# A change to a kernel

A Trainium2 kernel in Tile for eight cores. Each change is traced through the code before it is run; then its result is given, and at the end why.

## The inputs

From the reference program:

~~~python
D_MODEL = 1024
BATCH = 1
SEQ = 1024
DEPTH = 2
N_META = 16
EXPAND = 2
D_INNER = EXPAND * D_MODEL
BLOCK = 128
ROPE_THETA = 10000.0
EPS = 1e-6
NEG_INF = -1e30
MLA_HEADS = 8
MLA_Q_RANK = 384
MLA_KV_RANK = 256
MLA_NOPE = 128
MLA_ROPE = 64
MLA_QK = MLA_NOPE + MLA_ROPE
MLA_V = 128
MLA_WIDTH = MLA_HEADS * MLA_V
SWA_HEADS = 8
SWA_KV_HEADS = 2
SWA_REP = SWA_HEADS // SWA_KV_HEADS
SWA_HEAD_DIM = 128
SWA_WINDOW = 128
SWA_WIDTH = SWA_HEADS * SWA_HEAD_DIM
SWA_KV_WIDTH = SWA_KV_HEADS * SWA_HEAD_DIM
LRU_WIDTH = D_INNER
LRU_BLOCKS = 16
LRU_BLOCK_DIM = LRU_WIDTH // LRU_BLOCKS
LRU_C = 8.0
CONV_WIDTH = 4
CONV_PAD_LEFT = 2
CONV_PAD_RIGHT = 1
EVEN_SPLITS = (MLA_Q_RANK, MLA_KV_RANK, MLA_ROPE, SWA_WIDTH, SWA_KV_WIDTH, SWA_KV_WIDTH, D_INNER)
EVEN_IN = MLA_Q_RANK + MLA_KV_RANK + MLA_ROPE + SWA_WIDTH + 2 * SWA_KV_WIDTH + D_INNER
ODD_SPLITS = (LRU_WIDTH, D_INNER)
ODD_IN = LRU_WIDTH + D_INNER
N_EVEN = (DEPTH + 1) // 2
N_ODD = DEPTH // 2
~~~

The reference program's inputs, by name, type and shape, before any split over the cores:

~~~text
x: bfloat16 [1, 1024, 1024]
meta_tokens: bfloat16 [16, 1024]
norm_g: bfloat16 [2, 1024]
even_w_in: bfloat16 [1, 1024, 4288]
mla_g_q_lat: bfloat16 [1, 384]
mla_g_kv_lat: bfloat16 [1, 256]
mla_w_uq: bfloat16 [1, 384, 8, 192]
mla_w_ukv: bfloat16 [1, 256, 8, 256]
mla_g_qn: bfloat16 [1, 192]
mla_g_kn: bfloat16 [1, 192]
swa_g_qn: bfloat16 [1, 128]
swa_g_kn: bfloat16 [1, 128]
swa_sink: bfloat16 [1, 8]
even_w_out: bfloat16 [1, 2048, 1024]
odd_w_in: bfloat16 [1, 1024, 4096]
lru_conv_w: bfloat16 [1, 4, 2048]
lru_conv_b: bfloat16 [1, 2048]
lru_w_a: bfloat16 [1, 2, 16, 128, 128]
lru_b_a: bfloat16 [1, 2, 2048]
lru_w_x: bfloat16 [1, 2, 16, 128, 128]
lru_b_x: bfloat16 [1, 2, 2048]
lru_lambda: bfloat16 [1, 2, 2048]
odd_w_out: bfloat16 [1, 2048, 1024]
~~~

## The kernel

This version passes the check below. Parts that the changes do not touch are left out, as marked.

~~~python
import numpy as np
import concourse.bass as bass
from concourse import mybir
BF = mybir.dt.bfloat16
FP = mybir.dt.float32
HF = mybir.dt.float16
ACT = mybir.ActivationFunctionType
ALU = mybir.AluOpType
AX = mybir.AxisListType
W8 = ("core_a", "core_b", "hbm")
GROUPS = [list(range(8))]
T = 1040
EPS = 1e-6
def input_shard_spec():
    return {
        "x": (None, W8, None),
        "mla_w_uq": (None, None, W8, None),
        "mla_w_ukv": (None, None, W8, None),
        "swa_sink": (None, W8),
        "lru_conv_w": (None, None, W8),
        "lru_conv_b": (None, W8),
        "lru_w_a": (None, None, W8, None, None),
        "lru_b_a": (None, None, W8),
        "lru_w_x": (None, None, W8, None, None),
        "lru_b_x": (None, None, W8),
        "lru_lambda": (None, None, W8),
    }
def _tables():
    pos = np.concatenate([np.arange(16, T), np.arange(16)]).astype(np.float32)
    def cs(dim):
        inv = (10000.0 ** (-np.arange(0, dim, 2, dtype=np.float32) / dim)).astype(np.float32)
        ang = pos[:, None] * inv[None, :]
        return np.cos(ang).astype(np.float32).T, np.sin(ang).astype(np.float32).T
    cm, sm = cs(64)
    c, s = cs(128)
    tm = np.concatenate([cm, cm, -sm, sm], 0)
    tq = np.stack([np.concatenate([c, c], 0), np.concatenate([s, -s], 0)], 1)
    big = np.concatenate([tq, tm[:, None]], 1).astype(np.float16)
    z = np.zeros((64, T), np.float32)
    tk = np.stack([np.concatenate([cm, cm, z], 0), np.concatenate([sm, -sm, z], 0)], 1)
    own = np.concatenate([tq, tk], 1)
    own = np.stack([np.concatenate([own[:, :, r * 128:r * 128 + 128], own[:, :, 1024:]], 2) for r in range(8)])
    return big, own.astype(np.float16)
def _consts():
    import ml_dtypes
    ident = np.eye(128, dtype=np.float32)
    r = np.arange(128)
    perm = np.zeros((128, 128), np.float32)
    perm[r, (r + 64) % 128] = 1
    ones = np.ones((128, 128), np.float32)
    perm64 = np.zeros((128, 64), np.float32)
    perm64[r[:64], (r[:64] + 32) % 64] = 1
    dup = np.zeros((128, 128), np.float32)
    dup[r[:64], r[:64]] = 1
    dup[r[:64], r[:64] + 64] = 1
    sel = np.zeros((128, 128), np.float32)
    sel[64] = 192.0
    sel[96] = 192.0
    hf = np.concatenate([ident, ones, perm, perm64, dup, sel], 1).astype(np.float16)
    i = r[:, None]
    j = r[None, :]
    prev = np.where(j >= i, 0.0, -1e30)
    nxt = np.where(j <= i, 0.0, -1e30)
    mm = np.where(j <= 112 + i, 0.0, -1e30)
    bf = np.concatenate([ident, ones, prev, nxt, mm], 1).astype(ml_dtypes.bfloat16)
    u = np.concatenate([hf[:, 0:256].view(np.uint16), hf[:, 384:448].view(np.uint16), bf.view(np.uint16),
                        hf[:, 256:384].view(np.uint16), hf[:, 448:].view(np.uint16)], 1)
    return u.view(ml_dtypes.bfloat16)
def kernel(tc, ins, outs):
    nc = tc.nc
    import contextlib
    te, ve, se, gp, sy = nc.tensor, nc.vector, nc.scalar, nc.gpsimd, nc.sync
    big_np, own_np = _tables()
    con_np = _consts()
    tab_d = nc.inline_tensor(big_np, name="ropetab")
    own_d = nc.inline_tensor(own_np, name="ropeown")
    con_d = nc.inline_tensor(con_np, name="consts")
    pid = nc.partition_id()
    def after(dma, ins_):
        tc.add_manual_dep(
            dma.ins, ins_.ins.name,
            mybir.DependencyInfo(mybir.DependencyClass.Sync, mybir.DependencyReason.DATA), reason="pace")
    LNEXP = "natural_log_exp_and_others"
    with contextlib.ExitStack() as es:
        cst = es.enter_context(tc.sbuf_pool(name="cst", bufs=1))
        esp = contextlib.ExitStack()
        psS = esp.enter_context(tc.tile_pool(name="psS", bufs=1, space=bass.MemoryType.PSUM))
        esa = contextlib.ExitStack()
        psA = esa.enter_context(tc.tile_pool(name="psA", bufs=1, space=bass.MemoryType.PSUM))
        def ph(shape=(128, 512), dt=FP, name="h"):
            return psA.tile(list(shape), dt, name=name, tag="h", bufs=6)
        def psw(shape, dt=FP, name="sw"):
            return psS.tile(shape, dt, name=name, tag="sw", bufs=1)
        def psm(shape, dt=FP, name="sm"):
            return psS.tile(shape, dt, name=name, tag="sm", bufs=1)
        es0 = contextlib.ExitStack()
        p0 = es0.enter_context(tc.sbuf_pool(name="p0", bufs=1))
        E = mybir.EngineType
        esm = contextlib.ExitStack()
        esm.enter_context(tc.manual_schedule(engines={E.PE, E.Activation, E.DVE}))
        R_, M_ = slice(0, 1024), slice(1024, 1040)
        se.preload_act_table_set(LNEXP)
        xt = cst.tile([128, 1024], BF, name="xt")
        xm = p0.tile([16, 1024], BF, name="xm", tag="th", bufs=2)
        xm2 = cst.tile([2, 1024], BF, name="xm2")
        con = cst.tile([128, con_np.shape[1]], BF, name="con")
        rowsg = cst.tile([16, 128], BF, name="rowsg")
        rows0 = cst.tile([32, 128], BF, name="rows0")
        rows1 = cst.tile([64, 128], BF, name="rows1")
        g0b = p0.tile([128, 1024], BF, name="g0b", tag="qraw")
        wrm = p0.tile([128, 512], BF, name="wrm", tag="warm")
        ve.memset(wrm[:], 0.0)
        ve.memset(rows0[:], 0.0)
        epsc = cst.tile([128, 1], FP, name="epsc")
        ve.memset(epsc[:], EPS)
        epsc2 = cst.tile([1, 1], FP, name="epsc2")
        gp.memset(rows1[:], 0.0)
        sy.dma_start(out=xt[:], in_=ins["x"][0])
        se.dma_start(out=xm[:], in_=ins["meta_tokens"][:, :])
        sy.dma_start(out=con[:, 0:576], in_=con_d[:, 0:576])
        se.dma_start(out=g0b[:], in_=ins["norm_g"][0:1, :].to_broadcast([128, 1024]))
        conh0 = con[:, 0:320].bitcast(HF)
        identh, onesh, perm64 = conh0[:, 0:128], conh0[:, 128:256], conh0[:, 256:320]
        identb, onesb = con[:, 320:448], con[:, 448:576]
        masks = con[:, 576:960]
        conh = con[:, 960:].bitcast(HF)
        permh, duph, selh = conh[:, 0:128], conh[:, 128:256], conh[:, 256:384]
        G1 = 8
        GQL, GKL, GKR, SGK, SGQ = 0, 3, 5, 6, 7
        GQN, GQR, GKN = 0, 1, 2
        CW, CB, BA, BX, LAM = 4, 12, 14, 18, 22
        def row0(r, src, n=1, w=128):
            se.dma_start(out=rows0[r:r + n, 0:w], in_=src)
        def row1(r, src, n=1, lo=0, hi=128):
            sy.dma_start(out=rows1[r:r + n, lo:hi], in_=src)
        w_sp = p0.tile([128, 8, 1216], BF, name="w_sp", tag="A")
        win = ins["even_w_in"][0].rearrange("(k p) e -> p k e", p=128)
        for h in range(2):
            ks_ = slice(4 * h, 4 * h + 4)
            sy.dma_start(out=w_sp[:, ks_, 0:704], in_=win[:, ks_, 0:704])
        w_q = p0.tile([128, 8, 128], BF, name="w_q")
        sy.dma_start(out=w_q[:], in_=win[:, :, bass.ds(pid * 128 + 704, 128)])
        row0(GKR, ins["mla_g_kn"][:, 128:192], 1, 64)
        row0(SGK, ins["swa_g_kn"][:, :])
        row0(SGQ, ins["swa_g_qn"][:, :])
        row0(GQL, ins["mla_g_q_lat"][0].rearrange("(k p) -> k p", p=128), 3)
        row0(GKL, ins["mla_g_kv_lat"][0].rearrange("(k p) -> k p", p=128), 2)
        town = p0.tile([128, 4, 144], HF, name="town")
        sy.dma_start(out=town[:], in_=own_d[bass.ds(pid, 1)].rearrange("o p a f -> (o p) a f"))
        wps = ph(name="wps")
        def warm(n):
            for _ in range(n):
                te.matmul(wps[:], wrm[:, 0:128], wrm[:], start=True, stop=True)
        warm(14)
        def rstd(out, in_, d, tmp):
            p = in_.shape[0]
            se.activation(tmp, in_, ACT.Ln, bias=epsc[0:p, :], scale=1.0 / d)
            se.activation(out, tmp, ACT.Exp, scale=-0.5)
        zst = p0.tile([128, 1], FP, name="zst")
        zr = p0.tile([128, 1], FP, name="zr")
        zl = p0.tile([128, 1], FP, name="zl")
        mst = p0.tile([16, 1], FP, name="mst")
        mrs = p0.tile([16, 1], FP, name="mrs")
        mls = p0.tile([16, 1], FP, name="mls")
        junk = p0.tile([128, 1024], BF, name="junk", tag="mpt", bufs=2)
        junk2 = p0.tile([16, 1024], BF, name="junk2", tag="th", bufs=2)
        se.activation(junk[:], xt[:], ACT.Square, accum_out=zst[:])
        ve.tensor_tensor(junk2[:], xm[:], xm[:], ALU.mult)
        ve.tensor_reduce(mst[:], junk2[:], AX.X, ALU.add)
        rstd(zr[:], zst[:], 1024.0, zl[:])
        rstd(mrs[:], mst[:], 1024.0, mls[:])
        zt = p0.tile([128, 1024], HF, name="zt", tag="mpt", bufs=2)
        zsend = p0.tile([128, 8, 128], HF, name="zsend")
        zc = p0.tile([128, 8, 144], HF, name="zc")
        zps = []
        for h in range(2):
            hs_ = slice(h * 512, h * 512 + 512)
            ve.scalar_tensor_tensor(zt[:, hs_], xt[:, hs_], zr[:, 0:1], g0b[:, hs_], ALU.mult, ALU.mult)
            zp = ph([128, 4, 128], HF, name="zps")
            zps.append(zp)
            for k in range(4):
                kk = 4 * h + k
                te.transpose(zp[:, k], zt[:, kk * 128:(kk + 1) * 128], identh)
        for h in range(2):
            zcopy = ve.tensor_copy(zsend[:, 4 * h:4 * h + 4], zps[h][:])
            se.copy(zc[:, 4 * h:4 * h + 4, 0:128], zps[h][:])
        warm(9)
        zall = p0.tile([128, 8, 8, 128], HF, name="zall")
        pace = p0.tile([1, 8], FP, name="pace")
        paced = []
        def nosync(a, b):
            tc.add_manual_dep(a.ins, b.ins.name,
                              mybir.DependencyInfo(mybir.DependencyClass.NoSync, mybir.DependencyReason.DATA),
                              reason="issue order")
        def gate_dma(trig):
            n = len(paced)
            m = gp.memset(pace[:, n:n + 1], 0.0)
            nosync(m, trig)
            paced.append(m)
            return m
        def coll(o, i, stream, **kw):
            with tc.collective(replica_groups=GROUPS, shared_outs=[o], sems=1, stream=stream) as cc:
                inc = cc.remote_dma_broadcast_einops(o, i, remote_sem=cc.sems[0], **kw)
                cc.wait_inc(cc.sems[0], inc, acquire=[o])
                return cc.last_trigger
        coll(zall[:], zsend[:], "s0", repeat="R p k f -> S p R k f")
        zm = p0.tile([16, 1024], HF, name="zm", tag="th", bufs=2)
        ve.scalar_tensor_tensor(zm[:], xm[:], mrs[:], g0b[0:16], ALU.mult, ALU.mult)
# ... lines 209 to 212 left out
        def ld(o, i, a=None):
            d_ = sy.dma_start(out=o, in_=i)
            after(d_, zcopy if a is None else a)
        wuq = p0.tile([128, 3, 192], BF, name="wuq")
        ld(wuq[:], ins["mla_w_uq"][0, :, 0, :].rearrange("(k p) e -> p k e", p=128))
        wukv = p0.tile([128, 2, 256], BF, name="wukv")
# ... lines 219 to 224 left out
        row1(GKN, ins["mla_g_kn"][:, 0:128])
        sy.dma_start(out=rowsg[:], in_=ins["norm_g"][:, :].rearrange("l (k p) -> (l k) p", p=128))
        row1(LAM, ins["lru_lambda"][0].rearrange("d (j p) -> (d j) p", p=128), 4)
        row1(CW, ins["lru_conv_w"][0].rearrange("t (j p) -> (t j) p", p=128), 8)
# ... lines 229 to 231 left out
        sink = p0.tile([128, 1], BF, name="sink")
        sy.dma_start(out=sink[:], in_=ins["swa_sink"][0:1, 0:1].to_broadcast([128, 1]))
        SCQ, SKV, SKP, NA = 0, 384, 640, 768
        SKS, SVS, NB = 0, 256, 512
        sndA = p0.tile([128, NA], HF, name="sndA")
        sndB = p0.tile([128, NB], HF, name="sndB")
        met = p0.tile([128, 8, 16], HF, name="met")
        kp2 = p0.tile([128, 2, 144], HF, name="kp2")
        cols0 = cst.tile([128, 32], FP, name="cols0")
# ... lines 241 to 244 left out
        for col, nb in ((0, 3), (384, 2)):
# ... lines 246 to 251 left out
            sq = p0.tile([128, nb, 144], BF, name="sq%d" % nb)
# ... lines 253 to 258 left out
        rs = p0.tile([128, 2, 144], FP, name="lrs")
        rl = p0.tile([128, 2, 144], FP, name="lrl")
        def lat_stats(i, nb, dim):
            for b in range(nb):
                te.matmul(lst[i], onesb, lps[2 * i + 1][:, b], start=b == 0, stop=b == nb - 1)
            rstd(rs[:, i], lst[i], dim, rl[:, i])
        def lat_out(i, nb, off, mb):
            lp = lps[2 * i]
            r3 = rs[:, i:i + 1]
            ve.tensor_tensor(sndA[:, off:off + nb * 128].rearrange("p (b f) -> p b f", b=nb), lp[:, :, 0:128],
                             r3[:, :, 0:128].to_broadcast([128, nb, 128]), ALU.mult)
            return ve.tensor_tensor(met[:, mb:mb + nb], lp[:, :, 128:144],
                                    r3[:, :, 128:144].to_broadcast([128, nb, 16]), ALU.mult)
        lat_stats(0, 3, 384.0)
        psq = p0.tile([64, 144], BF, name="psq")
        se.activation(psq[:], pp[:], ACT.Square)
        lat_stats(1, 2, 256.0)
        pab = p0.tile([64, 2, 144], HF, name="pab")
# ... lines 277 to 290 left out
        latA = p0.tile([128, 8, NA], HF, name="latA")
        acopy = gate_dma(coll(latA[:], sndA[:], "s1", repeat="R p f -> S p R f"))
        ld(w_sp[:, :, 704:1216], win[:, :, 1728:2240], acopy)
        tab = p0.tile([128, 3, T], HF, name="tab", tag="C")
        ld(tab[:], tab_d[:, :, :], acopy)
        w_g = p0.tile([128, 8, 2, 128], BF, name="w_g", tag="wg")
        for m in range(2):
            ld(w_g[:, :, m], win[:, :, bass.ds(pid * 128 + 2240 + 1024 * m, 128)], acopy)
        wuf = p0.tile([128, 3, 256], HF, name="wuf")
        wkf = p0.tile([128, 2, 256], HF, name="wkf")
        for k in range(2):
            gpi = gp.tensor_scalar(wkf[:, k], wukv[:, k], cols0[:, GKL + k:GKL + k + 1], 1.0, ALU.mult, ALU.mult)
            nosync(gpi, acopy)
        for k in range(3):
            gpi = gp.tensor_scalar(wuf[:, k, 0:192], wuq[:, k], cols0[:, GQL + k:GQL + k + 1], 1.0, ALU.mult, ALU.mult)
            nosync(gpi, acopy)
        gp.tensor_copy(wuf[:, :, 192:224], wuf[:, :, 160:192])
        gp.tensor_copy(wuf[:, :, 224:256], wuf[:, :, 128:160])
        sqq = p0.tile([128, T], BF, name="sqq", tag="th", bufs=2)
        qraw = p0.tile([128, T], HF, name="qraw", tag="qraw")
# ... lines 311 to 322 left out
        def qstats(out, sqs):
            ve.memset(out[:], 1.0)
            for t in range(9):
                n = 128 if t < 8 else 16
                for i, (s_, pr) in enumerate(sqs):
                    te.matmul(out[0:n, t:t + 1], s_[0:pr, t * 128:t * 128 + n], onesb[0:pr, 0:1],
                              start=i == 0, stop=i == len(sqs) - 1)
        def qscale(nsc, sc, ss, d):
            tmp = p0.tile([128, 9], FP, name="qsl", tag="qsl", bufs=2)
            rstd(sc[:], ss[:], float(d), tmp[:])
            ve.tensor_scalar(nsc[:], sc[:], -float(d) ** -0.5, None, ALU.mult)
            ve.tensor_scalar(sc[:], sc[:], float(d) ** -0.5, None, ALU.mult)
        cols = cst.tile([128, 64], FP, name="cols")
# ... lines 336 to 338 left out
        colsg = cst.tile([128, 16], FP, name="colsg")
# ... lines 340 to 343 left out
        CS = (slice(0, 512), slice(512, 1024))
        ksq = p0.tile([128, T], BF, name="ksq", tag="sqt", bufs=2)
        rkb = p0.tile([128, T], FP, name="rkb", tag="D")
        rkl = rkb
        k1T = p0.tile([128, T], HF, name="k1T")
        k2T = p0.tile([128, T], HF, name="k2T")
        q1T = p0.tile([128, T], HF, name="q1T")
        q2T = p0.tile([128, T], HF, name="q2T")
        sq1 = p0.tile([128, T], BF, name="sq1", tag="sqt", bufs=2)
        sq2 = p0.tile([128, T], BF, name="sq2", tag="th", bufs=2)
# ... lines 354 to 365 left out
        def uq(i, co, c):
            pb = ph(name="uq")
            for k in range(3):
                te.matmul(pb[:], wuf[:, k, co:co + 128],
                          latA[:, 4 * c:4 * c + 4, k * 128:k * 128 + 128], start=k == 0, stop=k == 2)
            return pb
        def uqm(i, co):
            for k in range(3):
                te.matmul(mm_[:, i], wuf[:, k, co:co + 128], met[:, k], start=k == 0, stop=k == 2)
# ... lines 375 to 406 left out
        sqk = p0.tile([128, 2, 144], BF, name="sqk")
        se.activation(sqk[:], kp[:], ACT.Square)
        kst = ph([128, 2, 144], name="kst")
        vsm = p0.tile([16, 256], HF, name="vsm")
# ... lines 411 to 414 left out
        krs = p0.tile([128, 2, 144], FP, name="krs")
        krl = p0.tile([128, 2, 144], FP, name="krl")
        rstd(krs[:], kst[:], 128.0, krl[:])
        se.copy(sndB[:, SVS:SVS + 256], np1[:])
        kn_ = p0.tile([128, 2, 144], HF, name="kn_")
        ve.scalar_tensor_tensor(kn_[:], kp[:], cols0[:, SGK:SGK + 1], krs[:], ALU.mult, ALU.mult)
        kab = p0.tile([128, 2, 2, 144], HF, name="kab")
        for q in range(2):
            ve.tensor_tensor(kab[:, q], kn_[:], town[:, q:q + 1, :].to_broadcast([128, 2, 144]), ALU.mult)
        tmg = p0.tile([128, T], HF, name="tmg")
# ... lines 425 to 437 left out
        latB = p0.tile([128, 8, NB], HF, name="latB")
        kcopy = gate_dma(coll(latB[:], sndB[:], "s2", repeat="R p f -> S p R f"))
        w0 = cst.tile([128, 16, 1024], BF, name="w0")
        w0v = ins["even_w_out"][0].rearrange("(k p) f -> p k f", p=128)
        for c in range(8):
            ld(w0[:, 2 * c:2 * c + 2], w0v[:, 2 * c:2 * c + 2], kcopy)
        w1r = cst.tile([128, 8, 4, 128], BF, name="w1r")
        w1v = ins["odd_w_in"][0].rearrange("(k p) e -> p k e", p=128)
        ld(w1r[:, :, 0:2], w1v[:, :, bass.ds(pid * 256, 256)].rearrange("p k (j f) -> p k j f", j=2), kcopy)
        ld(w1r[:, :, 2:4], w1v[:, :, bass.ds(pid * 256 + 2048, 256)].rearrange("p k (j f) -> p k j f", j=2), kcopy)
        wlr = cst.tile([128, 2, 2, 2, 128], BF, name="wlr")
        for q, nm in enumerate(("lru_w_a", "lru_w_x")):
            for d in range(2):
                ld(wlr[:, q, d], ins[nm][0, d].rearrange("j p e -> p j e"), kcopy)
        w1f = w1r.bitcast(HF) if hasattr(w1r, "bitcast") else w1r[:].bitcast(HF)
        ld(xm2[:], ins["meta_tokens"][bass.ds(pid * 2, 2), :], kcopy)
        q2p.append(uq(1, 128, 1))
        ve.tensor_tensor(q2T[:, CS[1]], q2p[1][:], tmg[:, CS[1]], ALU.mult)
# ... lines 456 to 462 left out
        qab = p0.tile([128, 2, T], HF, name="qab")
        qsT = p0.tile([128, T], HF, name="qsT", tag="qraw")
        for q in range(2):
            ve.tensor_tensor(qab[:, q], qraw[:], tab[:, q], ALU.mult)
        vv = p0.tile([128, 9, 128], HF, name="vv")
# ... lines 468 to 487 left out
        scq = p0.tile([128, 9], FP, name="scq")
        nscq = p0.tile([128, 9], FP, name="nscq")
# ... lines 490 to 492 left out
        scm = p0.tile([128, 9], FP, name="scm")
        nscm = p0.tile([128, 9], FP, name="nscm")
        qscale(nscm, scm, ssm, 192)
        spl = cst.tile([128, 4], FP, name="spl")
        ab = cst.tile([128, 4], FP, name="ab")
        bh = cst.tile([128, 8], FP, name="bh")
# ... lines 499 to 505 left out
        cdg = cst.tile([128, 8, 128], HF, name="cdg")
        for i in range(8):
            gp.tensor_scalar(cdg[:, i], identh, cols[:, CW + i:CW + i + 1], 1.0, ALU.mult, ALU.mult)
        for k in range(8):
            gp.tensor_scalar(w1f[:, k], w1r[:, k], colsg[:, G1 + k:G1 + k + 1], 1.0, ALU.mult, ALU.mult)
        pv_ = nc.vector.partition_id()
        g4 = nc.vector.snap(pv_ // 4)
        ksT = p0.tile([128, T], HF, name="ksT")
        vsw = p0.tile([128, 8, 128], HF, name="vsw")
        vsmw = p0.tile([16, 128], HF, name="vsmw")
# ... lines 516 to 519 left out
        nsink = p0.tile([128, 1], FP, name="nsink")
        ve.tensor_scalar(nsink[:], sink[:], -1.0, None, ALU.mult)
        ys = [cst.tile([128, 8, 130], BF, name="ys%d" % m) for m in range(2)]
        gs = p0.tile([128, 2, T], HF, name="gs")
        def epi_a(t0, nt, linv):
            n = 128 if t0 < 8 else 16
            dg = p0.tile([128, 4, 128], HF, name="dg", tag="dg", bufs=2)
            ve.tensor_tensor(dg[0:n, 0:nt, 0:n], identh[0:n, 0:n].unsqueeze(1).to_broadcast([n, nt, n]),
                             linv[0:n, t0:t0 + nt].unsqueeze(2).to_broadcast([n, nt, n]), ALU.mult)
            return dg
        def epi_b(t0, nt, dg, lb):
            n = 128 if t0 < 8 else 16
            te.matmul(lb[:, 0:nt * n], onesh[0:n, :], dg[0:n, 0:nt, 0:n], start=True, stop=True)
        def epi_c(m, t0, nt, o, lb):
            w = nt * (128 if t0 < 8 else 16)
            gl = p0.tile([128, 512], HF, name="gl", tag="gl", bufs=2)
            ve.scalar_tensor_tensor(gl[:, 0:w], lb[:, 0:w], 0.5, gs[:, m, t0 * 128:t0 * 128 + w], ALU.mult, ALU.mult)
            if t0 < 8:
                ve.tensor_tensor(ys[m][:, t0:t0 + nt, 0:128], o.rearrange("p (s f) -> p s f", s=nt),
                                 gl[:, 0:w].rearrange("p (s f) -> p s f", s=nt), ALU.mult)
            else:
                ve.tensor_tensor(ys[m][:, :, 128:130], o.rearrange("p (s f) -> p s f", s=8),
                                 gl[:, 0:16].rearrange("p (s f) -> p s f", s=8), ALU.mult)
        snm = p0.tile([128, 9], FP, name="snm")
        sl_ = p0.tile([128, 9], FP, name="sl_")
        ve.memset(snm[:], 0.0)
        ve.memset(sl_[:], 0.5)
        smr = p0.tile([128, 9], FP, name="smr")
        ssk = p0.tile([128, 9], FP, name="ssk")
        slv = p0.tile([128, 9], FP, name="slv")
        osb = p0.tile([128, T], FP, name="osb", tag="C")
        st = {}
        def kbs_of(t):
            if t == 8:
                return [(0, 0)], 0, 144, 128
            if 0 < t < 7:
                return [(0, t - 1), (128, t + 1), (256, t)], 0, 400, 384
            return [(128, 1 if t == 0 else 6), (256, t)], 128, 400, 384
        def swa_s(t):
# ... lines 559 to 563 left out
            if t == 8:
                te.matmul(sc[0:n, 0:128], qt, ksT[:, 0:128], start=True, stop=False)
                te.matmul(sc[0:n, 0:128], identb[0:16, 0:16], masks[0:16, 256:384], start=False, stop=True)
                te.matmul(sc[0:n, 128:144], qt, ksT[:, M_], start=True, stop=True)
            else:
                if 0 < t < 7:
                    te.matmul(sc[:, 0:256], qt,
                              ksT[:, R_].rearrange("p (b f) -> p b f", f=128)[:, t - 1:t + 2:2, :],
                              start=True, stop=False)
                    te.matmul(sc[:, 0:256], identb, masks[:, 0:256], start=False, stop=True)
                else:
                    kb = 1 if t == 0 else 6
                    mo = 128 if t == 0 else 0
                    te.matmul(sc[:, 128:256], qt, ksT[:, kb * 128:kb * 128 + 128], start=True, stop=False)
                    te.matmul(sc[:, 128:256], identb, masks[:, mo:mo + 128], start=False, stop=True)
                te.matmul(sc[:, 256:384], qt, ksT[:, tc0:tc0 + 128], start=True, stop=True)
                te.matmul(sc[:, 384:400], qt, ksT[:, M_], start=True, stop=True)
        def swa_max(t):
            n = 128 if t < 8 else 16
            _, lo, hi, _ = kbs_of(t)
            ve.tensor_reduce(smr[0:n, t:t + 1], st["sc", t][0:n, lo:hi], AX.X, ALU.max)
            ve.tensor_scalar(snm[0:n, t:t + 1], smr[0:n, t:t + 1], nscq[0:n, t:t + 1], nsink[0:n, :], ALU.mult, ALU.min)
        def swa_exp(t):
            n = 128 if t < 8 else 16
            _, lo, hi, _ = kbs_of(t)
            pt = p0.tile([128, 400], HF, name="spt", tag="spt", bufs=2)
            st["pt", t] = pt
            se.activation(pt[0:n, lo:hi], st["sc", t][0:n, lo:hi], ACT.Exp, bias=snm[0:n, t:t + 1],
                          scale=scq[0:n, t:t + 1], accum_out=sl_[0:n, t:t + 1])
        def swa_tr(t):
# ... lines 594 to 602 left out
            pts = p0.tile([128, 4, 128], HF, name="pts", tag="pts", bufs=2)
# ... lines 604 to 607 left out
        def swa_pv(t):
            n = 128 if t < 8 else 16
            kbs, _, _, _ = kbs_of(t)
            pts = st["pts", t]
            op_ = st["ptp", t][:, 4:6].rearrange("p a f -> p (a f)").bitcast(FP)
            for i, (co, kb) in enumerate(kbs):
                te.matmul(op_[:, 0:n], vsw[:, kb], pts[:, i, 0:n], start=i == 0, stop=False)
            te.matmul(op_[:, 0:n], vsmw[:], pts[0:16, 3, 0:n], start=False, stop=True)
            se.copy(osb[:, t * 128:t * 128 + n], op_[:, 0:n])
        def swa_end0():
            ve.tensor_scalar(ssk[:], snm[:], nsink[:], None, ALU.subtract)
            se.activation(ssk[:], ssk[:], ACT.Exp)
        def swa_end1():
            ve.tensor_tensor(slv[:], sl_[:], ssk[:], ALU.add)
            ve.reciprocal(slv[:], slv[:])
            st["sdg"] = epi_a(0, 4, slv), epi_a(4, 4, slv)
        def swa_end2(t0):
            nt = 4 if t0 < 8 else 1
            w = nt * (128 if t0 < 8 else 16)
            dg = st["sdg"][t0 // 4] if t0 < 8 else epi_a(8, 1, slv)
            lb = psw([128, 512], name="lbs")
            epi_b(t0, nt, dg, lb)
            epi_c(1, t0, nt, osb[:, t0 * 128:t0 * 128 + w], lb)
        sms = p0.tile([128, 9, 16], FP, name="sms")
        mxm = p0.tile([128, 9], FP, name="mxm")
        mxr = p0.tile([128, 9], FP, name="mxr")
        nmx = p0.tile([128, 9], FP, name="nmx")
        lsum = p0.tile([128, 3, 9], FP, name="lsum")
        pT = p0.tile([128, 9, T], HF, name="pT", tag="A")
        pm_all = p0.tile([128, 9, 16], HF, name="pm_all")
        ve.memset(nmx[:], 0.0)
        ve.memset(lsum[:], 0.5)
        def mla_meta():
            smm = pmid([128, 9, 16], name="smm")
            for t in range(9):
                n = 128 if t < 8 else 16
                te.matmul(smm[0:n, t], q1T[:, t * 128:t * 128 + n], k1T[:, M_], start=True, stop=False)
                te.matmul(smm[0:n, t], q2T[:, t * 128:t * 128 + n], k2T[:, M_], start=False, stop=True)
            ve.memset(sms[:], 0.0)
            ve.tensor_copy(sms[:, 0:8], smm[:, 0:8])
            ve.tensor_copy(sms[0:16, 8], smm[0:16, 8])
            ve.tensor_reduce(mxm[:], sms[:], AX.X, ALU.max)
            ve.tensor_tensor(sms[:], sms[:], scm[:].unsqueeze(2).to_broadcast([128, 9, 16]), ALU.mult)
        def mla_s(t):
            n = 128 if t < 8 else 16
            ts_ = slice(t * 128, t * 128 + n)
            sb_ = pbig("ms")
            st["sb", t] = sb_
            for c in range(2):
                te.matmul(sb_[0:n, CS[c]], q1T[:, ts_], k1T[:, CS[c]], start=True, stop=False)
            for c in range(2):
                te.matmul(sb_[0:n, CS[c]], q2T[:, ts_], k2T[:, CS[c]], start=False, stop=True)
        def mla_max(t):
            n = 128 if t < 8 else 16
            ve.tensor_reduce(mxr[0:n, t:t + 1], st["sb", t][0:n], AX.X, ALU.max)
            ve.scalar_tensor_tensor(nmx[0:n, t:t + 1], mxr[0:n, t:t + 1], mxm[0:n, t:t + 1], nscm[0:n, t:t + 1],
                                    ALU.max, ALU.mult)
        def mla_exp(t):
            n = 128 if t < 8 else 16
            pt = p0.tile([128, 1024], HF, name="mpt", tag="mpt", bufs=2)
            st["mpt", t] = pt
            se.activation(pt[0:n], st["sb", t][0:n], ACT.Exp, bias=nmx[0:n, t:t + 1], scale=scm[0:n, t:t + 1],
                          accum_out=lsum[0:n, 0, t:t + 1])
        def mla_tr(t):
            n = 128 if t < 8 else 16
            ts_ = slice(t * 128, t * 128 + n)
            tp = pmid([128, 8, 128], HF, name="mtp")
            for kb in range(8):
                te.transpose(tp[:, kb, 0:n], st["mpt", t][0:n, kb * 128:kb * 128 + 128], identh[0:n, 0:n])
            ve.tensor_copy(pT[:, 0:4, ts_], tp[:, 0:4, 0:n])
            st["tp", t] = tp
        def mla_hi(t):
            n = 128 if t < 8 else 16
            se.copy(pT[:, 4:8, t * 128:t * 128 + n], st["tp", t][:, 4:8, 0:n])
        def grp(t0):
            return (16, 1) if t0 == 8 else (128, 2)
        def grp_a(t0):
            n, nt = grp(t0)
            g_ = slice(t0, t0 + nt)
            ve.tensor_tensor(sms[0:n, g_], sms[0:n, g_], nmx[0:n, g_].unsqueeze(2).to_broadcast([n, nt, 16]), ALU.add)
            se.activation(pm_all[0:n, g_], sms[0:n, g_], ACT.Exp)
# ... lines 689 to 701 left out
        def grp_c(t0):
            n, nt = grp(t0)
            w = n * nt
            cs_ = slice(t0 * 128, t0 * 128 + w)
            op_ = pmid([128, 512], name="opm")
            epi_b(t0, nt, st["dg", t0], op_[:, 256:512])
            for kb in range(8):
                te.matmul(op_[:, 0:w], vv[:, kb], pT[:, kb, cs_], start=kb == 0, stop=False)
            te.matmul(op_[:, 0:w], vv[0:16, 8], pT[0:16, 8, cs_], start=False, stop=True)
            epi_c(0, t0, nt, op_[:, 0:w], op_[:, 256:512])
        def gate(m, c):
            gb = ph(name="gb")
            for k in range(8):
                te.matmul(gb[:], w_g[:, k, m], zall[:, 4 * c:4 * c + 4, k, :], start=k == 0, stop=k == 7)
            th = p0.tile([128, 512], HF, name="thh", tag="thh", bufs=2)
            se.activation(th[:], gb[:], ACT.Tanh, scale=0.5)
            ve.scalar_tensor_tensor(gs[:, m, CS[c]], th[:], 1.0, gb[:], ALU.add, ALU.mult)
        def gate_meta():
            gm = ph([128, 2, 16], name="gm")
            for m in range(2):
                for k in range(8):
                    te.matmul(gm[:, m], w_g[:, k, m], zc[:, k, 128:144], start=k == 0, stop=k == 7)
            th = p0.tile([128, 2, 16], HF, name="thm")
            se.activation(th[:], gm[:], ACT.Tanh, scale=0.5)
            ve.scalar_tensor_tensor(gs[:, :, M_], th[:], 1.0, gm[:], ALU.add, ALU.mult)
        hps = [None] * 3
        HK = ((0, 3), (3, 3), (6, 2))
        def out_res(g):
            k0, nk = HK[g]
            hp = hps[g]
            first = True
            for k in range(k0, k0 + nk):
                ds_ = slice(k * 128, k * 128 + 128)
                te.matmul(hp[:, k - k0, 0:128], xt[:, ds_], identb, start=first, stop=False, skip_group_check=True)
                first = False
                te.matmul(hp[:, k - k0, 128:130], xm2[:, ds_], identb[0:2, 0:2], start=False, stop=False, skip_group_check=True)
        def out_part(g, m):
            k0, nk = HK[g]
            hp = hps[g]
            for k in range(k0, k0 + nk):
                ds_ = slice(k * 128, k * 128 + 128)
                for r in range(8):
                    te.matmul(hp[:, k - k0], w0[:, m * 8 + r, ds_], yr[m][:, r],
                              start=False, stop=m == 0 and r == 7, skip_group_check=True)
        yr = [cst.tile([128, 8, 130], BF, name="yr%d" % m) for m in range(2)]
        def swa_step(j, mid):
            if 0 < j <= 9:
                swa_pv(j - 1)
            if j < 8:
                swa_s(j + 1)
                swa_max(j + 1)
            mid[0]()
            if j < 9:
                swa_tr(j)
            mid[1]()
            if j < 8:
                swa_exp(j + 1)
# ... lines 759 to 766 left out
        psB = esb.enter_context(tc.tile_pool(name="psB", bufs=1, space=bass.MemoryType.PSUM))
        def pbig(name):
            return psB.tile([128, 1024], FP, name=name, tag="big", bufs=2)
        def pmid(shape, dt=FP, name="mid"):
            return psB.tile(shape, dt, name=name, tag="mid", bufs=2)
# ... lines 772 to 775 left out
            mla_max(t)
        mla_exp(order[0])
        grp_a(8)
        for i, t in enumerate(order):
            def m0():
                if i < 8:
                    mla_exp(order[i + 1])
                mla_tr(t)
            def m1():
                if i < 7:
                    mla_s(order[i + 2])
                    mla_max(order[i + 2])
                mla_hi(t)
            swa_step(4 + i, (m0, m1))
            if i == 0:
                grp_b(8)
            elif i == 1:
                grp_c(8)
            elif i % 2 == 0:
                grp_b(t - 1)
            elif i > 2:
                grp_c(t - 2)
            if i % 2 == 1 and i < 8:
                grp_a(t)
            if i == 5:
                swa_end0()
            elif i == 6:
                swa_end1()
                swa_end2(0)
            elif i == 7:
                swa_end2(4)
                swa_end2(8)
                coll(yr[1][:], ys[1][:], "s0", rearrange="R p S f -> S p R f")
        se.preload_act_table_set(LNEXP)
        hps[0] = psw([128, 3, 130], name="hp0")
        out_res(0)
        grp_c(6)
        coll(yr[0][:], ys[0][:], "s1", rearrange="R p S f -> S p R f")
        out_part(0, 1)
        hps[1] = psm([128, 3, 130], name="hp1")
        out_res(1)
        out_part(1, 1)
        es0.close()
        esb.close()
        esd = contextlib.ExitStack()
        psD = esd.enter_context(tc.tile_pool(name="psD", bufs=1, space=bass.MemoryType.PSUM))
        es1 = contextlib.ExitStack()
        p1 = es1.enter_context(tc.sbuf_pool(name="p1", bufs=1))
        hps[2] = psD.tile([128, 3, 130], FP, name="hp2", tag="hp2", bufs=1)
        out_res(2)
        out_part(2, 1)
        hT = p1.tile([128, 8, 130], FP, name="hT")
        hsq = p1.tile([128, 8, 130], BF, name="hsq")
        hss = psD.tile([128, 130], FP, name="hss", tag="hss", bufs=1)
        for g, (k0, nk) in enumerate(HK):
            out_part(g, 0)
            se.activation(hsq[:, k0:k0 + nk], hps[g][:, 0:nk], ACT.Square)
            ve.tensor_copy(hT[:, k0:k0 + nk], hps[g][:, 0:nk])
        for k in range(8):
            te.matmul(hss[:], onesb, hsq[:, k], start=k == 0, stop=k == 7)
        hrs = p1.tile([128, 130], FP, name="hrs")
        hrl = p1.tile([128, 130], FP, name="hrl")
        rstd(hrs[:], hss[:], 1024.0, hrl[:])
        z1s = [p1.tile([128, 4, 130], HF, name="z1s%d" % h) for h in range(2)]
        z1 = [p1.tile([128, 8, 4, 130], HF, name="z1_%d" % h, tag="z1_%d" % h) for h in range(2)]
        for h in range(2):
            ve.tensor_tensor(z1s[h][:], hT[:, 4 * h:4 * h + 4], hrs[:].unsqueeze(1).to_broadcast([128, 4, 130]), ALU.mult)
            trig_z1 = coll(z1[h][:], z1s[h][:], "s%d" % (2 + h), repeat="R p k f -> S p R k f")
        se.preload_act_table(ACT.Tanh)
        hhi = p1.tile([128, 8, 128], BF, name="hhi")
        hlo = p1.tile([128, 8, 128], BF, name="hlo")
        h_i = gp.tensor_copy(hhi[:], hT[:, :, 0:128])
        nosync(h_i, trig_z1)
        gp.tensor_tensor(hlo[:], hT[:, :, 0:128], hhi[:], ALU.subtract)
        zgate = gp.memset(epsc2[:], 0.0)
        nosync(zgate, trig_z1)
        w2 = p1.tile([128, 16, 1024], BF, name="w2")
        w2v = ins["odd_w_out"][0].rearrange("(k p) f -> p k f", p=128)
        for c in range(8):
            ld(w2[:, 2 * c:2 * c + 2], w2v[:, 2 * c:2 * c + 2], zgate)
        esd.close()
        esp.close()
        psC = es.enter_context(tc.tile_pool(name="psC", bufs=1, space=bass.MemoryType.PSUM))
        def b3(name):
            return psC.tile([128, 1536], FP, name=name, tag="b3", bufs=2)
        def m1(name, shape=(128, 512)):
            return psC.tile(list(shape), FP, name=name, tag="m1", bufs=2)
        CH = ((0, 512), (512, 1024), (1024, 1040))
        def p1half(b, c, name):
            pb = m1(name)
            for k in range(8):
                te.matmul(pb[:], w1f[:, k, b], z1[k // 4][:, 4 * c:4 * c + 4, k % 4, 0:128], start=k == 0, stop=k == 7)
            return pb
        us = [p1.tile([128, T + 3], HF, name="u%d" % j) for j in range(2)]
        xcs = [p1.tile([128, T], HF, name="xc%d" % j) for j in range(2)]
        for j in range(2):
            gp.memset(us[j][:, 0:2], 0.0)
            gp.memset(us[j][:, T + 2:T + 3], 0.0)
        def u_half(j, c):
            pb = p1half(j, c, "ub")
            se.copy(us[j][:, 18 + 512 * c:18 + 512 * c + 512], pb[:])
        def u_meta(j):
            pm_ = m1("um", (128, 8, 2))
            for k in range(8):
                te.matmul(pm_[:], w1f[:, k, j], z1[k // 4][:, :, k % 4, 128:130], start=k == 0, stop=k == 7)
            se.copy(us[j][:, 2:18], pm_[:].rearrange("p a f -> p (a f)"))
        def conv(j):
            cb = b3("cb")
            for c0, c1 in CH:
                for tp_ in range(4):
                    te.matmul(cb[:, c0:c1], cdg[:, tp_ * 2 + j], us[j][:, c0 + tp_:c1 + tp_], start=tp_ == 0, stop=tp_ == 3)
            for c0, c1 in ((0, 512), (512, 1040)):
                ve.tensor_scalar(xcs[j][:, c0:c1], cb[:, c0:c1], cols[:, CB + j:CB + j + 1], None, ALU.add)
        ths, as_, hds = {}, {}, {}
        def ri(j, d, q):
            rb = b3("rb")
            for c0, c1 in CH:
                te.matmul(rb[:, c0:c1], wlr[:, q, d, j], xcs[j][:, c0:c1], start=True, stop=True)
            th = p1.tile([128, T], HF, name="thl", tag="thl%d" % q, bufs=2)
            bc = bh[:, q * 4 + d * 2 + j:q * 4 + d * 2 + j + 1]
            se.activation(th[:], rb[:, 0:T], ACT.Tanh, bias=bc, scale=0.5)
            ths[j, d, q] = th
        def ae(j, d):
            sc_ = spl[:, d * 2 + j:d * 2 + j + 1]
            a = p1.tile([128, T], FP, name="a", tag="a", bufs=2)
            se.activation(a[:], ths[j, d, 0][:], ACT.Exp, bias=sc_, scale=sc_)
            ve.tensor_scalar(a[:], a[:], 1.0, None, ALU.min)
            a2 = p1.tile([128, T], FP, name="a2", tag="a2", bufs=2)
            ve.tensor_tensor(a2[:], a[:], a[:], ALU.mult)
            t1 = p1.tile([128, T], HF, name="t1", tag="t1", bufs=2)
            ve.scalar_tensor_tensor(t1[:], ths[j, d, 1][:], 1.0, xcs[j][:], ALU.add, ALU.mult)
            as_[j, d] = a, a2, t1
        def scan(j, d):
            a, a2, t1 = as_[j, d]
            s = p1.tile([128, T], HF, name="s", tag="s", bufs=2)
            se.activation(s[:], a2[:], ACT.Sqrt, bias=0.25, scale=-0.25)
            bb = p1.tile([128, T], HF, name="bb", tag="bb", bufs=2)
            ve.tensor_tensor(bb[:], t1[:], s[:], ALU.mult)
            h_ = p1.tile([128, T], HF, name="h_", tag="h%d" % d, bufs=2)
            if d == 0:
                ve.tensor_tensor_scan(h_[:], a[:], bb[:], 0.0, ALU.mult, ALU.add)
            else:
                ve.tensor_tensor_scan(h_[:, ::-1], a[:, ::-1], bb[:, ::-1], 0.0, ALU.mult, ALU.add)
            hds[j, d] = h_
        ggs = [p1.tile([128, 1024], HF, name="gg%d" % j) for j in range(2)]
        def g1(j, c):
            pb = p1half(2 + j, c, "g1")
            th = p1.tile([128, 512], HF, name="thg", tag="thg", bufs=2)
            se.activation(th[:], pb[:], ACT.Tanh, scale=0.5)
            ve.scalar_tensor_tensor(ggs[j][:, 512 * c:512 * c + 512], th[:], 1.0, pb[:], ALU.add, ALU.mult)
        y1s = [p1.tile([128, 8, 128], BF, name="y1s%d" % j) for j in range(2)]
        y1r = [p1.tile([128, 8, 128], BF, name="y1r%d" % j) for j in range(2)]
        def ysend(j):
            hs = p1.tile([128, 1024], HF, name="hs", tag="hs", bufs=2)
            ve.tensor_tensor(hs[:], hds[j, 0][:, 16:], hds[j, 1][:, 16:], ALU.add)
            ve.scalar_tensor_tensor(y1s[j][:], hs[:].rearrange("p (s f) -> p s f", s=8), 0.5,
                                    ggs[j][:].rearrange("p (s f) -> p s f", s=8), ALU.mult, ALU.mult)
            coll(y1r[j][:], y1s[j][:], "s%d" % j, rearrange="R p S f -> S p R f")
        u_half(0, 0)
        u_meta(0)
        u_half(0, 1)
        conv(0)
        u_half(1, 0)
        ri(0, 0, 0)
        u_meta(1)
        ri(0, 0, 1)
        ae(0, 0)
        u_half(1, 1)
        ri(0, 1, 0)
        ri(0, 1, 1)
        ae(0, 1)
        conv(1)
        scan(0, 0)
        scan(0, 1)
        ri(1, 0, 0)
        ri(1, 0, 1)
        ae(1, 0)
        g1(0, 0)
        ri(1, 1, 0)
        g1(0, 1)
        ysend(0)
        ri(1, 1, 1)
        ae(1, 1)
        g1(1, 0)
        g1(1, 1)
        scan(1, 0)
        scan(1, 1)
        fps = [m1("fp%d" % c) for c in range(2)]
        for c in range(2):
            for k in range(4):
                kk = 4 * c + k
                te.matmul(fps[c][:, k * 128:k * 128 + 128], hhi[:, kk], identb, start=k == 0, stop=False, skip_group_check=True)
                te.matmul(fps[c][:, k * 128:k * 128 + 128], hlo[:, kk], identb, start=False, stop=False, skip_group_check=True)
        def fpart(c, j):
            for r in range(8):
                te.matmul(fps[c][:], y1r[j][:, r], w2[:, 2 * r + j, c * 512:c * 512 + 512], start=False,
                          stop=j == 1 and r == 7, skip_group_check=True)
        fpart(0, 0)
        fpart(1, 0)
        ysend(1)
        fin = p1.tile([128, 2, 512], BF, name="fin")
        fall = [p1.tile([128, 8, 512], BF, name="fall%d" % c, tag="z1_%d" % c) for c in range(2)]
        ov = outs[0][0].rearrange("(r p) f -> p r f", p=128)
        for c in range(2):
            fpart(c, 1)
            ve.tensor_copy(fin[:, c], fps[c][:])
            coll(fall[c][:], fin[:, c], "s%d" % (2 + c), repeat="R p f -> S p R f")
            sy.dma_start(out=ov[:, :, c * 512:c * 512 + 512], in_=fall[c][:])
        esm.close()
        es1.close()
~~~

## The check

Each version is built for the chip and then run in the instruction-level simulator with its race detector on. The run must end, and the outputs must be finite and agree with the reference within bounds. A version can fail by a data race, a semaphore race, a deadlock, NaN or inf, wrong values, a read of memory that it has not written, or a refusal by the build. The simulator fills memory that was never written with NaN and refuses most reads of bytes that still belong to an earlier tile. Tile gives a tile its slot at its first write; tiles of one tag take their slots in the order in which the code first writes them, while other ready work may be reordered; a deadlock over slots is found when the kernel is built.

## Change 1, to the kernel above

~~~diff
--- before.py
+++ after.py
@@ -1,6 +1,7 @@
 import numpy as np
 import concourse.bass as bass
 from concourse import mybir
+from concourse.replica_groups import PhysicalAddress, get_dma_mask_from_physical, logical_to_physical_core_id
 BF = mybir.dt.bfloat16
 FP = mybir.dt.float32
 HF = mybir.dt.float16
@@ -973,13 +974,33 @@
         fpart(0, 0)
         fpart(1, 0)
         ysend(1)
-        fin = p1.tile([128, 2, 512], BF, name="fin")
-        fall = [p1.tile([128, 8, 512], BF, name="fall%d" % c, tag="z1_%d" % c) for c in range(2)]
+        fin = p1.tile([128, 4, 256], BF, name="fin")
+        fall = [p1.tile([128, 8, 256], BF, name="fall%d" % q, tag=("z1_0", "z1_1", "a2", "a2")[q],
+                        bufs=(1, 1, 2, 2)[q]) for q in range(4)]
         ov = outs[0][0].rearrange("(r p) f -> p r f", p=128)
-        for c in range(2):
-            fpart(c, 1)
-            ve.tensor_copy(fin[:, c], fps[c][:])
-            coll(fall[c][:], fin[:, c], "s%d" % (2 + c), repeat="R p f -> S p R f")
-            sy.dma_start(out=ov[:, :, c * 512:c * 512 + 512], in_=fall[c][:])
+        for q in range(4):
+            gp.memset(fall[q][:], 0.0)
+        for q in range(4):
+            c, o = q // 2, q % 2 * 256
+            for r in range(8):
+                te.matmul(fps[c][:, o:o + 256], y1r[1][:, r], w2[:, 2 * r + 1, q * 256:q * 256 + 256], start=False,
+                          stop=r == 7, skip_group_check=True)
+            ve.tensor_copy(fin[:, q], fps[c][:, o:o + 256])
+        with tc.collective(replica_groups=GROUPS, shared_outs=[f[:] for f in fall], sems=4, stream="s2") as cc:
+            for arm in tc.SwitchCoreId([E.Pool], n=256):
+                base = arm.logical - arm.logical % 8
+                par = arm.node_id_4 & 1
+                phys = [logical_to_physical_core_id(base + r, par, trn_type="TRN2") for r in range(8)]
+                root = PhysicalAddress.from_phys(phys[0])
+                mine = arm.logical % 8
+                masks = [get_dma_mask_from_physical(p, phys[0]) for p in phys]
+                for q in range(4):
+                    cc.remote_dma(fall[q][:, mine], fin[:, q], remote_sem=cc.sems[q], pid=root.pnc,
+                                  routing_id=root.rid, dma_engine_mask=masks[mine])
+                if mine == 0:
+                    for q in range(4):
+                        cc.wait_inc(cc.sems[q], sum(bin(m).count("1") for m in masks), acquire=[fall[q][:]])
+        for q in range(4):
+            sy.dma_start(out=ov[:, :, q * 256:q * 256 + 256], in_=fall[q][:])
         esm.close()
         es1.close()
~~~

### Trace

1. The diff, in order.
   - Import: adds `PhysicalAddress`, `get_dma_mask_from_physical` and `logical_to_physical_core_id`.
   - `fin` goes from [128, 2, 512] to [128, 4, 256], still BF.
   - `fall` goes from two [128, 8, 512] tiles to four [128, 8, 256] tiles, on tags z1_0, z1_1, a2, a2.
   - A loop of four `gp.memset(fall[q][:], 0.0)` calls is added.
   - The `fpart(c, 1)` calls become four quarter loops of eight matmuls and one copy, on `fps[0]` and `fps[1]`.
   - Two broadcast `coll` calls on s2 and s3 become one collective on s2 with four semaphores. Its arms are chosen by core id; every arm sends, and one arm in eight waits.
   - Four output DMAs replace two.

2. Quarter arithmetic.
   - For q=0, c=0 and o=0: the matmuls write `fps[0][:, 0:256]` and read `w2` columns 0:256.
   - For q=1, o=256 and the columns are 256:512.
   - For q=3, c=1, o=256 and the columns are 768:1024, which equals c*512+o.
   - The weight index `2 * r + 1` is the old `2 * r + j` at j=1. The left operand `y1r[1][:, r]` is [128, 128], so each output is [128, 256].
   - Indices and shapes agree with the old product.

3. PSUM flags. Does any quarter clear another's sum? The seeding matmul has `start=k == 0` once per bank, and everything later has `start=False`. By the Trainium skill's PSUM page, a matmul without `first_mm` adds where the bit is set. The hhi/hlo matmuls set the bits on all 512 columns, and no added line starts a new group. The moved stop flag has no observable effect on hardware by that page. The sums survive.

4. Bank collision. At q=0 VectorE reads `fps[0][:, 0:256]`, and at q=1 TensorE writes columns 256:512 of the same 2 KiB bank. The skill's PSUM page says disjoint columns of one bank still collide. Both accesses are to one tile, `fps[0]`, and Tile serialises a same-bank pair from two engines within a tensor. The q=1 matmuls therefore wait for the q=0 copy, and q=3 waits for q=2 in the same way. This costs overlap but leaves no race.

5. Slots. z1_h holds 8*4*130*2 = 8320 bytes per partition, and a `fall` tile needs 8*256*2 = 4096. The a2 tiles hold 1040*4 = 4160 bytes with two slots, so 4096 fits there too. `fin` remains 2048 bytes, so there is no growth.
   - On a2 the write order is ae(0,0), ae(0,1), ae(1,0), ae(1,1), then fall[2], fall[3]. The last two take the slots of ae(1,0) and ae(1,1).
   - The last readers of those are the Sqrt activations in `scan(1, 0)` and `scan(1, 1)`, both issued earlier.
   - The z1 tiles are last read by `g1(1, 1)`, also earlier on TensorE.

6. Can the Pool memsets close a cycle? They need the z1 and a2 releases of step 5. Those come from the g1 matmuls and the scan activations, which wait on none of the new memsets. `fpart(c, 0)` waits for y1r[0], sent by `ysend(0)` on Pool. Even a memset placed early waits only for g1(1,1) and scan(1,1), both ahead of that `fpart`. No cycle appears.

7. Operands of the memset and copies. `gp.memset` writes SBUF only, which suits GpSimd. `ve.tensor_copy` takes one PSUM input and writes SBUF in BF. `remote_dma` reads SBUF `fin[:, q]`, [128, 256], and writes `fall[q][:, mine]`, also [128, 256]. All are legal for their memories.

8. Incoming writes against the root's memset. Could a peer's data land before the root zeroes its tile? `shared_outs` names all four tiles and the memsets precede the collective in code. Its ready signals are what peers wait for, so tracking of the tiles should put those signals after the memsets. The sending side reads `fin`, whose four copies precede the collective. The internals of `remote_dma` are not shown, so this rests on that declared sharing.

9. Semaphore counts. For q=0 on the root, eight sources each send once with `masks[mine]`, and the root waits for the sum of the bits of all eight masks on `cc.sems[0]`. The skill's DMA page has each participating engine post +1, which fits counting mask bits if this call posts only those. Each q has its own semaphore, so one quarter's increments cannot meet another's wait. The other seven cores receive no increments and do not wait, so none hangs on a missing one.

10. What each core then holds. Trace logical id 0: `mine` is 0, and after the four waits all eight slots of each `fall[q]` are filled, so its output is complete. Trace logical id 3: `mine` is 3, and it sends its four pieces with `pid=root.pnc`, to the root's `fall[q][:, 3]`. Nothing writes core 3's own `fall[q]` except the memset. Logical id 7 is the same, with slot 7.

11. The final reads. `sy.dma_start(out=ov[:, :, q * 256:q * 256 + 256], in_=fall[q][:])` stands outside the arms, so every core runs it. On cores 1 to 7 the bytes are written (zero), so no NaN and no unwritten read occurs. But those cores write 1024 x 1024 zeros as the result. Is there a line that makes only core 0's `outs` count? None: `input_shard_spec` shards inputs only, and the kernel before the change broadcasts so that every core writes the whole result.

12. Weighing. Sums, banks, slots and counts close. The certain effect is that seven of eight cores return zeros, finite and wrong, on every schedule. If the comparison reads core 0 alone the version passes, since core 0's result is whole. Builder refusal of a wait in one arm only is a lesser possibility. The forecast is wrong values on the non-root cores, with real doubt over which cores' outputs are compared.

Verdict before the run: it gives wrong values (chance of passing: 40 in 100).

### Result

The version passed the check.

## Why change 1 passed

A near version read memory that it had not written, or went out of bounds:

~~~text
concourse.bass_interp.WorkerFailure: Worker process crashed during simulation: 2 (exit code 1), 3 (exit code 1), 4 (exit code 1), 5 (exit code 1), 6 (exit code 1), 7 (exit code 1), 8 (exit code 1)
Worker 2 raised RuntimeError: Attempt to read data for sbuf tensor fall0_1850 (id: 219) accessed memory that's potentially conflicting with
- z1_0_1516 (line 841, id: 165)
(The other workers' errors are in this exception's `raised`, and on stderr.)
~~~

From that version to this one:

~~~diff
--- before.py
+++ after.py
@@ -980,4 +980,6 @@
         ov = outs[0][0].rearrange("(r p) f -> p r f", p=128)
         for q in range(4):
+            gp.memset(fall[q][:], 0.0)
+        for q in range(4):
             c, o = q // 2, q % 2 * 256
             for r in range(8):
~~~

The riskiest place is the final read. On logical cores whose `mine` is not 0, every `cc.remote_dma(fall[q][:, mine], ...)` targets `root.pnc`. No data arrives in their own `fall[q]`, yet `sy.dma_start(out=ov[:, :, q * 256:q * 256 + 256], in_=fall[q][:])` runs on every core.

`gp.memset(fall[q][:], 0.0)` keeps that read legal: it is the local write that fills the bytes `fall` took over from `z1_0`, `z1_1` and the two `a2` slots. The near version differs only in lacking the memset loop. There workers 2 to 8 failed and worker 1 is not listed. That fits seven non-root cores, with the root's tiles filled by the sends. The printed message names `fall0_1850` against `z1_0_1516`. The rule, that most reads of bytes still belonging to an earlier tile are refused, comes from the check's text, and this message shows such a refusal.

The root's read is covered by `cc.wait_inc(..., acquire=[fall[q][:]])`. It executes nothing itself, but the DMA after the join waits for the largest announced count, and the join pads the other arms up to it.

The non-root cores thus store zeros. Since the version passed, the comparison likely takes the root's output only; no printed line states this. No chip run is shown.

The trace in hindsight. Steps 11 and 12 went wrong. Step 11 asked "Is there a line that makes only core 0's `outs` count?" and answered "None", arguing from the old broadcast. That the old kernel filled every core's output does not show that every output is compared. The printed check never says which cores it reads, so calling those zeros "wrong" was unsupported; that the seven cores return zeros on every schedule is true. The `mine == 0` wait and the zero memset pointed to a root-only result, though they did not prove it. Step 12 even named that case and then ranked it second.

Step 9 is right that none hangs, but its reason, that the other cores "do not wait", is false: `cc.wait_inc` only declares a count, every core's DMA after the join waits for the largest announced one, and the join pads the other arms to the root's total, which is why their DMAs get through. Step 1's "one arm in eight waits" has the same error.

Step 11 did state correctly that the memset prevents an unwritten read; without it, the near version read bytes of `fall0` that still belonged to `z1_0`. The zeros it named are in the passing version.

To carry over. When a broadcast becomes a gather to one core, check that each remaining core has written locally whatever it still reads after the join, and establish which cores' outputs are compared before calling their placeholder values wrong.
